# A change to a kernel

A Trainium2 kernel in raw Bass. Each change is traced through the code before it is run; then its result is given, and at the end why.

## The inputs

From the reference program:

~~~python
D_MODEL = 1024
BATCH = 1
SEQ = 256
DEPTH = 2
N_META = 16
CHUNK = 128
D_MIX = D_MODEL
RET_HEADS = 4
RET_DK = 128
RET_DV = 128
RET_WIDTH = RET_HEADS * RET_DV
RET_THETA = 10000.0
DIFF_HEADS = 4
DIFF_D = 64
DIFF_DV = 2 * DIFF_D
DIFF_WIDTH = DIFF_HEADS * DIFF_DV
ROPE_THETA = 500000.0
ROPE_DIMS = DIFF_D // 4
D_FF = 2816
EPS = 1e-6
IN_SIZES = (
    RET_HEADS * RET_DK,
    RET_HEADS * RET_DK,
    RET_WIDTH,
    RET_WIDTH,
    DIFF_HEADS * 2 * DIFF_D,
    DIFF_HEADS * 2 * DIFF_D,
    DIFF_WIDTH,
)
D_IN = sum(IN_SIZES)
DEPTH_2 = 1
GRID_W = 64
CTX_LEN = 256
HEAD_DIM = 64
A_WIDTH = D_MODEL // 4
A_HEADS = A_WIDTH // HEAD_DIM
A_CHUNK = 128
B_WIDTH = D_MODEL // 2
B_HEADS = B_WIDTH // HEAD_DIM
B_KV_HEADS = 2
B_GROUP = B_HEADS // B_KV_HEADS
B_KV_WIDTH = B_KV_HEADS * HEAD_DIM
Q_BLOCK = 128
ROPE_AXIS_DIM = HEAD_DIM // 2
ROPE_BASE = 10000.0
C_WIDTH = D_MODEL // 4
C_HEADS = C_WIDTH // HEAD_DIM
C_CHUNK = 64
MIX_WIDTH = A_WIDTH + B_WIDTH + C_WIDTH
def setup_inputs(seed=0):
    out = dict(first_inputs(seed))
    for name, value in second_inputs(seed + 1).items():
        if name != "x":
            out[name + "_2"] = value
    return out
def setup_inputs(seed=0):
    import zlib
    import numpy as np
    out = dict(_drawn_inputs(seed))
    spreads = {}
    factors = {'ctx_2': 3.681,
     'norm1_w_2': 8.0,
     'b_s_2': 8.0,
     'q_norm_w_2': 8.0,
     'k_norm_w_2': 8.0,
     'hgrn_norm_w_2': 8.0,
     'norm2_w_2': 6.037,
     'b_grp_2': 7.973,
     'b_exp_2': 26.775}
    for name, (base, spread) in spreads.items():
        noise = np.random.default_rng([zlib.crc32(name.encode()), seed]).standard_normal(out[name].shape)
        drawn = base * np.exp(spread * noise) if base else spread * noise
        out[name] = __import__('jax').numpy.asarray(drawn.astype(out[name].dtype))
    for name, factor in factors.items():
        out[name] = (out[name] * factor).astype(out[name].dtype)
    return out
~~~

## The kernel

This version passes the check below. Parts that the changes do not touch are left out, as marked.

~~~python
import math
from contextlib import ExitStack
import numpy as np
import concourse.bass as bass
from concourse import mybir
P = 128
D = 1024
C = D // P
META, SEQ = 16, 256
T = META + SEQ
DEPTH = 2
FF = 2816
F = FF // P
HEADS = 4
BLOCKS = [(0, 16), (16, 128), (144, 128)]
QUERIES = [(16, 128), (144, 128)]
# ... lines 17 to 19 left out
SLOT = 2048
NS = 7
SPLITS = 4
GU_SLOTS, DOWN_SLOTS = F, F // 2
IN_SLOTS, OUT_SLOTS = 14, C
# ... lines 25 to 31 left out
ARENA = 20304
# ... lines 33 to 42 left out
FILLS = []
# ... lines 44 to 51 left out
FILL = {key: m for m, key in enumerate(FILLS)}
HALVES = [(m, k) for m, key in enumerate(FILLS) if key[0] in ("ffn", "in", "out") for k in range(2)]
HALF_AT = {key: HALVES.index((m, 0)) for m, key in enumerate(FILLS) if key[0] in ("ffn", "in", "out")}
# ... lines 55 to 58 left out
TILES = ["dq0", "dk0", "dq1", "dk1", "dq2", "dk2", "dv0", "dv1", "dv2", "dv3", "dq3", "dk3", "rq0", "rk0", "rv0", "rv1",
# ... lines 60 to 63 left out
ROPE = {x: i for i, x in enumerate(x for x, t in enumerate(TILES) if t[1] in "qk")}
VALUE = {x: i for i, x in enumerate(x for x, t in enumerate(TILES) if t[1] == "v")}
GATE = {x: i for i, x in enumerate(x for x, t in enumerate(TILES) if t[1] == "g")}
TILE_BANK = [0, 1, 2, 3, 4, 6, 7, 0, 1, 3, 4, 6] + [7, 6] * 8
# ... lines 68 to 94 left out
PASSES = 256 // CAP
CTX = 256
KEYS = SEQ + CTX
# ... lines 98 to 104 stand in the diff
    at = 0
    for name, n in items:
        table[name] = (at, n)
# ... lines 108 to 115 left out
N_CON = _columns(CON, [
    ("ones", P), ("eps", 1), ("one", 1), ("eps2", 1),
# ... lines 118 to 121 left out
def constants():
# ... lines 123 to 125 left out
        at, n = CON[name]
# ... lines 127 to 145 left out
    parts = []
# ... lines 147 to 173 left out
def build(nc, stream_ffn, stream_in, stream_out, stream_mod, stream_in2, stream_out2, stream_expert,
# ... lines 175 to 177 left out
    with ExitStack() as ctx:
# ... lines 179 to 183 left out
        ring_at = nc.sbuf_base - 4 * 12 * SLOT
        arena = sb("arena", [P, ARENA])
        arena_at = nc.sbuf_base - 4 * ARENA
# ... lines 187 to 190 left out
        ps = ctx.enter_context(nc.psum_tensor("ps", [P, 8, 512], fp32))
# ... lines 192 to 212 left out
        def slot(s, *shape):
            return cut(ring, s * SLOT, *shape)
        def parts(name, byte, *shape):
            n = int(np.prod(shape))
            return cut(nc.alloc_sbuf_tensor_at(name, [P, n], f32r, offset=byte), 0, *shape)
        rest = 3 * C * T
        h = cut(arena, 0, C, T)
        x_hi = parts("x_hi", arena_at + 4 * C * T, C, T)
        x_lo = parts("x_lo", arena_at + 4 * 2 * C * T, C, T)
        w_split = [parts(f"w_split{b}", ring_at + 4 * (NS + b) * SLOT, 2, C, P) for b in range(SPLITS)]
        X_AT = (NS + SPLITS) * SLOT
        m = layout(ring, X_AT, [("rv", 3, 512), ("rstd", T)])
        rv, rstd = m["rv"], m["rstd"]
# ... lines 226 to 234 left out
        t_tables, t_cos, t_swap, vT, e_buf, rot = (m[x] for x in ("tables", "cos", "swap", "vT", "e", "rot"))
        gated = cut(arena, rest + 4 * T, HEADS, T)
        mix_sq, rgate = rot, rot
# ... lines 238 to 241 left out
        dv, aT_buf, first_mixed, sT = m["dv"], m["aT"], m["first"], m["sT"]
# ... lines 243 to 252 left out
        slot_full = [sem(f"slot_full{s}") for s in range(NS)]
        raw_done = sem("raw_done")
        hi_ready, split_ready, split_used = sem("hi_ready"), sem("split_ready"), sem("split_used")
        hid_ready, hid_hi_ready, hid_split_ready = sem("hid_ready"), sem("hid_hi_ready"), sem("hid_split_ready")
        h_ready, x_hi_ready, x_split_ready = sem("h_ready"), sem("x_hi_ready"), sem("x_split_ready")
        sq_ready, sq_summed, sumsq_ready, std_ready = (sem(x) for x in ("sq_ready", "sq_summed", "sumsq_ready", "std_ready"))
        gate_ready, gate_act_ready, gate_up_used = sem("gate_ready"), sem("gate_act_ready"), sem("gate_up_used")
        y_ready = sem("y_ready")
        sq_folded, swap_ready, rot_ready, vT_ready, rg_scaled, rg_ready = (
            sem(x) for x in ("sq_folded", "swap_ready", "rot_ready", "vT_ready", "rg_scaled", "rg_ready"))
# ... lines 263 to 273 left out
        at_z, at_k, at_t1 = C * T, C * T + 4 * KEYS, C * T + 8 * KEYS + SEQ
# ... lines 275 to 284 left out
        m = layout(ring, NS * SLOT, [("qraw", 4, SEQ), ("qsin", 4, SEQ), ("qcos", 4, SEQ), ("qsq", 4, SEQ), ("kraw", KEYS), ("ksq", KEYS),
# ... lines 286 to 290 left out
        m = layout(ring, X_AT, [("S", 8, P), ("va", 2, SEQ), ("mix", 2, 2, P)])
        S_acc, mlp_v, mlp_mix = m["S"], m["va"], m["mix"]
        m = layout(ring, X_AT, [("acc", SEQ), ("one_sq", SEQ), ("f2", C, P)])
        ctx_acc, ctx_sq, f2eps = m["acc"], m["one_sq"], m["f2"]
        last_sum = cut(ring, X_AT + 2 * SEQ + C * P, SEQ)
# ... lines 296 to 299 left out
        m = layout(arena, at_t1, [("oh", 2, SEQ), ("ohsq", 2, SEQ), ("ohstd", 2 * SEQ)])
        oh, oh_sq, oh_std = m["oh"], m["ohsq"], m["ohstd"]
# ... lines 302 to 307 stand in the diff
                                          ("turned", SEQ), ("zeros", SEQ)])
        xs, e_act, e_hid, hidT, sel, sel_gate, turned_gate, zeros = (
# ... lines 310 to 312 left out
        selT = parts("selT", arena_at + 4 * at_selT, SEQ)
        ye_hi, ye_lo = parts("ye_hi", arena_at, D), parts("ye_lo", arena_at + 4 * D, D)
# ... lines 315 to 345 left out
        new_full = iter([sem(f"big_full{b}") for b in range(2 * RING_SLOTS - NS - 2)])
# ... lines 347 to 355 left out
        f2_ready, spread_ready, ctx_sq_ready, ctx_summed, ctx_std_ready, ctx_scaled, ctx_ready = (
            sem(x) for x in ("f2_ready", "spread_ready", "ctx_sq_ready", "ctx_summed", "ctx_std_ready", "ctx_scaled", "ctx_ready"))
# ... lines 358 to 375 left out
        y2_ready, out2_done, x2_ready, sq3_ready, std3_ready, r3_ready = (
            sem(x) for x in ("y2_ready", "out2_done", "x2_ready", "sq3_ready", "std3_ready", "r3_ready"))
        logits_ready, gmax_ready, gates_exp_ready, top_ready, chosen_ready, ranks_ready, most_ready = (
            sem(x) for x in ("logits_ready", "gmax_ready", "gates_exp_ready", "top_ready", "chosen_ready", "ranks_ready", "most_ready"))
# ... lines 380 to 423 left out
        N_PAIRS = 2 * len(HEAD_PAIRS)
        Y2_ALL = 2 + N_PAIRS
# ... lines 426 to 428 left out
        def pair_factors(x, p):
            a, _, i = pair_of(p)
# ... lines 431 to 436 left out
        ident, ones, half_ones = K("ident"), K("ones"), K("half_ones")
# ... lines 438 to 441 left out
        def half_of(n):
            m, k = HALVES[n]
# ... lines 444 to 449 stand in the diff
        RET_SWAP = [i ^ 1 for i in range(32)]
        DIFF_SWAP = [i + 8 if i < 8 else i - 8 if i < 16 else i for i in range(32)]
        block = ctx.enter_context(nc.Block())
        @block.sync
        def _(sp):
            sp.dma_start(V("norms"), vectors[:, 0:6 * C]).then_inc(h_loaded, 16)
            sp.dma_start(h[:, 0:2], h_first[:, 0:2]).then_inc(h_loaded, 16)
            sp.dma_start(slot(0, SLOT)[:, 0:QUARTER], stream_ffn[0, 0, :, 0:QUARTER]).then_inc(quarter_loaded[0], 16)
            sp.dma_start(h[:, 2:4], h_first[:, 2:4]).then_inc(h_next_loaded, 16)
            sp.dma_start(slot(0, SLOT)[:, QUARTER:HALF], stream_ffn[0, 0, :, QUARTER:HALF]).then_inc(quarter_loaded[1], 16)
            sp.dma_start(h[:, 4:], h_first[:, 4:]).then_inc(h_rest_loaded, 16)
            sp.dma_start(slot(0, SLOT)[:, HALF:], stream_ffn[0, 0, :, HALF:]).then_inc(slot_full[0], 16)
            def source(key):
# ... lines 463 to 465 left out
            def projection(l, x, s):
                name, hd = TILES[x][:2], int(TILES[x][2])
                if name[1] == "q":
                    at = IN_AT[name[0]]
                    both = stream_in[l, at:at + 4].rearrange("(k j) p (i n) -> j i p k n", k=2, i=2)[hd // 2, hd % 2]
                    sp.dma_start(slot(s, 2, HALF), both).then_inc(slot_full[s], 16)
                elif name[1] == "v":
                    at = IN_AT[name[0]] + 4
                    for i in range(2):
                        for half in range(2):
                            rows = stream_in[l, at + half].rearrange("p (c h n) -> h p c n", c=4, h=HEADS)[hd + i]
                            sp.dma_start(slot(s, 2, 2, 4, P)[:, i, half], rows).then_inc(slot_full[s], 16)
                else:
                    sp.dma_start(slot(s, SLOT), stream_in[l, 12 + hd // 2]).then_inc(slot_full[s], 16)
            def projection2(name, s):
                by_tile = stream_in2.rearrange("q p (i c n) -> q i p c n", i=2, c=C)
                if name == "k":
                    for kv in range(2):
                        sp.dma_start(slot(s, C, 2, 64)[:, :, kv], by_tile[IN2_AT["k"], kv][:, :, 0:64]).then_inc(slot_full[s], 16)
                elif name in ("q01", "q23"):
                    for kv in range(2):
                        for j in range(2):
                            rows = by_tile[IN2_AT["q01"] + kv, int(name == "q23")][:, :, 64 * j:64 * j + 64]
                            sp.dma_start(slot(s, 2, C, 2, 64)[:, j, :, kv], rows).then_inc(slot_full[s], 16)
                else:
                    n = C * P if name == "av" else SLOT
                    sp.dma_start(slot(s, SLOT)[:, 0:n], stream_in2[IN2_AT[name], :, 0:n]).then_inc(slot_full[s], 16)
            for m, key in enumerate(FILLS):
                if m >= NS:
                    before = FILLS[m - NS]
                    if before in HALF_AT:
                        sp.wait_ge(split_ready, HALF_AT[before] + 3)
# ... lines 498 to 513 left out
                elif key[0] == "out":
                    both = stream_out[key[1], 2 * key[2]:2 * key[2] + 2].rearrange("o p n -> p o n")
                    sp.dma_start(slot(m % NS, 2, D), both).then_inc(slot_full[m % NS], 16)
                elif key[0] == "in2":
                    projection2(key[1], m % NS)
                elif key[0] == "out2":
                    both = stream_out2[2 * key[1]:2 * key[1] + 2].rearrange("o p n -> p o n")
                    sp.dma_start(slot(m % NS, 2, D), both).then_inc(slot_full[m % NS], 16)
                else:
                    src = source(key)
                    sp.dma_start(slot(m % NS, SLOT)[:, :src.shape[-1]], src).then_inc(slot_full[m % NS], 16)
# ... lines 525 to 538 left out
            def experts(pass_):
                for (unit, q), freed in zip(units(RING_SLOTS, 2 * RING_SLOTS), [None] + units(0, RING_SLOTS)):
# ... lines 541 to 545 left out
                    part = slice(q * BIG_HALF, (q + 1) * BIG_HALF)
# ... lines 547 to 552 left out
                with sp.Fori(2, TURNS) as i:
                    for unit in range(2 * RING_SLOTS):
                        whole(pass_, i, unit, True)
# ... lines 556 to 562 stand in the diff
            for u, b in ((0, 0), (1, 0), (1, 1)):
# ... lines 564 to 570 stand in the diff
            sp.wait_ge(most_ready, 1)
            with sp.If(sp.value_load(most[0:1, 0:1], min_val=0, max_val=SEQ) > CAP):
                with sp.Fori(1, PASSES) as pass_:
# ... lines 574 to 584 left out
        def _(pe):
            pe.wait_ge(mod_ready, 1)
            for _ in range(WARM):
                pe.matmul(ps[:, 7, 0:512], warm[:, 0:P], warm[:, 0:512], start=True, stop=True)
            def raw_slot(key, *shape):
                m = FILL[key]
                pe.wait_ge(slot_full[m % NS], full_count(m))
                return cut(ring, m % NS * SLOT, *shape)
            def norm_sum(n):
                pe.wait_ge(consts_loaded, 16)
                pe.wait_ge(sq_summed, n + 1)
                pe.matmul(ps[:, 7, 0:T], ones, (mix_sq if n % 3 == 1 else ffn_sq)[:, 0], start=True, stop=True).then_inc(sumsq_ready, 1)
            def product(to, w, k, hi, lo, first, last_):
                pe.matmul(to, w[:, 0, k], hi, start=first, stop=False)
                pe.matmul(to, w[:, 0, k], lo, start=False, stop=False)
                return pe.matmul(to, w[:, 1, k], hi, start=False, stop=last_)
            def split_half(n):
                pe.wait_ge(split_ready, n + 2)
                return w_split[n % SPLITS]
            def first_of_all(n0):
                for k in range(2):
                    w = w_split[0] if k == 0 else split_half(n0 + k)
                    for c in range(C):
                        if k == 0:
                            pe.wait_ge(x_split_ready, c + 1)
                            pe.wait_ge(split_ready, c // 4 + 1)
                        last = product(ps[:, k, 0:T], w, c, x_hi[:, c], x_lo[:, c], c == 0, c == C - 1)
                    last.then_inc(split_used, 1)
            def first_two(n, n0, banks, t=0):
                both = [split_half(n0), split_half(n0 + 1)]
                for c in range(C):
                    pe.wait_ge(x_split_ready, n * C + c + 1)
                    for k in range(2):
                        last = product(ps[:, banks[k], 0:T - t], both[k], c, x_hi[:, c, t:T], x_lo[:, c, t:T], c == 0, c == C - 1)
                        if c == C - 1:
                            last.then_inc(split_used, 1)
            def features(n, bank, t=0):
# ... lines 622 to 624 left out
                last.then_inc(split_used, 1)
# ... lines 626 to 685 left out
            def mixer(l, n):
# ... lines 687 to 689 left out
                def evicted(x):
                    if x in ROPE:
                        pe.wait_ge(swap_ready, l * ROTATED + ROPE[x] + 1)
                    elif x in VALUE:
                        pe.wait_ge(vT_ready, l * 2 * HEADS + VALUE[x] + 1)
                    else:
                        pe.wait_ge(rg_scaled, h0 + GATE[x] + 1)
# ... lines 697 to 705 left out
                def scores(u):
                    hd, t = divmod(u, 2)
                    t0, nt = QUERIES[t]
                    pe.wait_ge(rot_ready, l * ROTATED + 2 * hd + 2)
# ... lines 710 to 725 left out
                def turn(u):
                    pe.wait_ge(attn_ready, u0 + u + 1)
                    pe.wait_ge(turned_out, TURN_NO["a", l, u] - 1)
                    if u == 8:
                        last = pe.transpose(ps[0:META, 2, 0:P], e_buf[:, 0, 0, 0:META], ident)
                    else:
                        for b, (b0, _) in enumerate(BLOCKS[:u % 2 + 2]):
                            last = pe.transpose(ps[:, 2, b * P:b * P + P], e_buf[:, u % 2, 0, b0:b0 + P], ident)
                    last.then_inc(turned, 1)
                def values(u):
# ... lines 736 to 741 left out
                    if u == 8:
                        for hd in range(HEADS):
                            q = slice(32 * hd, 32 * hd + 32)
# ... lines 745 to 752 stand in the diff
                    pe.wait_ge(rot_ready, l * ROTATED + 2 * HEADS + 2 * hd + 2)
                    if hd == 0:
# ... lines 755 to 759 left out
                    last = pe.matmul(ps[0:META, 4, 416:448], k[:, 2 * P:T], q[:, 240:T], start=True, stop=True)
                    last.then_inc(ret_scores_ready, 1)
                def ret_values(hd):
                    cols = slice(hd * P, hd * P + P)
                    pe.wait_ge(turned_out, TURN_NO["v", l, HEADS + hd])
                    pe.wait_ge(ret_decayed, h0 + hd + 1)
                    last_rows = slice(32 * hd, 32 * hd + 32)
# ... lines 767 to 784 left out
                def steps(x):
# ... lines 786 to 812 left out
                        turn_back(ret_at + 1, 5, head_of(1))
                    if x % 2 == 1 and 0 <= (x - 3) // 2 < MOD_MIX:
# ... lines 815 to 821 stand in the diff
                        evicted(x - 1 - TILE_BANK[:x][::-1].index(bank))
                    w = split_half(n0 + x)
# ... lines 824 to 830 stand in the diff
                def out_part(o, chunks, first=False, last_=False):
                    w = w_split[(out0 + o) % SPLITS]
                    for c in chunks:
                        last = product(ps[:, OUT_BANK[o], 0:T - tok], w, c, y_hi[:, c, tok:T], y_lo[:, c, tok:T], first and c == 4, last_ and c == chunks[-1])
                    if last_:
                        last.then_inc(split_used, 1)
# ... lines 837 to 865 left out
            pe.wait_ge(spread_ready, 1)
# ... lines 867 to 887 left out
            pe.wait_ge(sq_summed, 3 * DEPTH + 1)
            pe.matmul(ps[:, 1, 0:SEQ], ones, last_sum, start=True, stop=True).then_inc(last_summed, 1)
# ... lines 890 to 1045 left out
            def values2(p):
# ... lines 1047 to 1050 left out
                else:
                    pe.wait_ge(y2_ready, 2 + max(p - 1, 0))
# ... lines 1053 to 1066 left out
            w = raw_slot(("in2", "av"), C, P)
# ... lines 1068 to 1071 left out
            for p in range(N_PAIRS):
# ... lines 1073 to 1075 left out
                if p >= 1:
                    values2(p - 1)
# ... lines 1078 to 1109 stand in the diff
            for b in range(4):
                if b == 3:
                    pe.wait_ge(gmax_ready, 1)
# ... lines 1113 to 1116 left out
            pe.matmul(ps[:, 4, E:2 * E], ones, R["chosen"][:, 0], start=False, stop=True).then_inc(ranks_ready, 1)
            pe.matmul(ps[:, 5, 0:2 * E], ones, chosen, start=True, stop=True).then_inc(ranks_ready, 1)
# ... lines 1119 to 1232 left out
        def _(act):
# ... lines 1234 to 1260 left out
            def deviation(n, bank, to):
# ... lines 1262 to 1264 left out
                nc.scalar.activation(to, ps[:, bank, 0:T], ACT.Sqrt, bias=eps, scale=1.0 / D).then_inc(std_ready, 1)
            def ffn(f, n):
# ... lines 1267 to 1269 left out
                if f == 0:
                    for k in range(2):
# ... lines 1272 to 1274 left out
                        nc.scalar.activation(w_split[0][:, 0, part], half_of(0)[:, part], ACT.Copy).then_inc(hi_ready, 1)
# ... lines 1276 to 1292 left out
                def hidden_hi(i):
                    act.wait_ge(hid_ready, f * F + i + 1)
                    if i >= HID_SPLITS:
                        act.wait_ge(split_used, down + i - HID_SPLITS + 1)
                    nc.scalar.activation(hid_hi[:, i % HID_SPLITS, t:T], hid[:, i, t:T], ACT.Copy).then_inc(hid_hi_ready, 1)
                for j in range(F):
                    if f == 2 * DEPTH - 1 and j == CTX_AT:
                        act.wait_ge(ctx_summed, 1)
                        nc.scalar.activation(ctx_r, ps[:, 2 * (j % 4) + 1, 0:SEQ], ACT.Copy).then_inc(ctx_std_ready, 1)
# ... lines 1302 to 1317 left out
            def mod_evac(batch):
                act.wait_ge(raw_done, RAW_AT["mod", min(MOD_SLOTS, (batch + 1) * MOD_MIX) - 1] + 1)
                nc.scalar.activation(mod_row, ps[:, 5, 256:512], ACT.Copy).then_inc(mod_row_ready, 1)
            def mixer(l, n):
                n0, u0, h0, d0 = HALF_AT["in", l, 0], 9 * l, HEADS * l, 10 * l
                units = UNITS_OF[l]
# ... lines 1324 to 1329 stand in the diff
                    nc.scalar.activation(to[:, first:first + 2, cols], ps[:, 2, first * P:first * P + 2 * P].rearrange("p (b d) -> p b d", b=2),
                                         ACT.Copy).then_inc(turned_out, 1)
                def exponentials(u):
# ... lines 1333 to 1335 left out
                    n_keys = META if u == 8 else sum(QUERIES[u % 2])
# ... lines 1337 to 1340 left out
                def turn(u):
# ... lines 1342 to 1344 left out
                    if u == 8:
                        last = nc.scalar.activation(aT_buf[0:META, 0, 0], ps[0:META, 2, 0:P], ACT.Copy)
# ... lines 1347 to 1350 left out
                def evacuate(u):
# ... lines 1352 to 1354 left out
                    source = ps[:, 3, t * P:t * P + P]
                    nc.scalar.activation(to, source, ACT.Copy)
                    nc.scalar.activation(source, source, ACT.Square, accum_out=o_ss[:, u:u + 1]).then_inc(o_evac, 1)
# ... lines 1358 to 1360 left out
                def diff_hi(n_, to, source):
                    act.wait_ge(back_ready, d0 + n_ + 1)
                    nc.scalar.activation(to, source, ACT.Identity, scale=sub_w[:, l:l + 1]).then_inc(y_hi_ready, 1)
                def diff_head_hi(hd):
                    diff_hi(hd, y_hi[:, 4 + hd, META:T], ps[:, 3, 0:256])
                def ret_hi(hd):
                    act.wait_ge(ret_gated, l * 5 + RET_ORDER[hd] + 1)
                    nc.scalar.activation(y_hi[:, hd, 0:256], gated[:, hd, 0:256], ACT.Copy).then_inc(y_hi_ready, 1)
                def gates(which):
                    for i in which:
                        act.wait_ge(rg_scaled, h0 + i + 1)
                        nc.scalar.activation(rgate[:, i], rgate[:, i], ACT.Silu).then_inc(rg_ready, 1)
# ... lines 1373 to 1454 left out
            nc.scalar.activation(flat(hg), ps[:, 1, 0:512], ACT.Copy).then_inc(proj2_evac, 1)
# ... lines 1456 to 1462 left out
            nc.scalar.activation(flat(zv[:, 0:2]), ps[:, 2, 0:512], ACT.Copy).then_inc(proj2_evac, 1)
            act.wait_ge(kd_turned, 1)
            for i in range(2):
                nc.scalar.activation(flat(kdT[:, 4 * i:4 * i + 4]), ps[:, i, 0:512], ACT.Copy).then_inc(kdT_ready, 1)
# ... lines 1467 to 1469 left out
            nc.scalar.activation(flat(zv[:, 2:4]), ps[:, 3, 0:512], ACT.Copy).then_inc(proj2_evac, 1)
# ... lines 1471 to 1473 left out
            nc.scalar.activation(flat(state), ps[:, 2, 0:SEQ], ACT.Copy).then_inc(state_ready, 1)
# ... lines 1475 to 1479 left out
            nc.scalar.activation(S_cross.rearrange("p h i d t -> p h (i d t)"), ps[:, 6:8, 0:512], ACT.Copy).then_inc(cross_ready, 1)
# ... lines 1481 to 1490 left out
            for hh in range(2):
                rows = slice(64 * hh, 64 * hh + 64)
# ... lines 1493 to 1498 stand in the diff
                nc.scalar.activation(flat(aq[:, j:j + 2]), ps[:, b, 0:512], ACT.Identity, scale=V("qn")).then_inc(proj2_evac, 1)
# ... lines 1500 to 1506 stand in the diff
                a, b, i = pair_of(p)
                act.wait_ge(s2_max_ready, p + 1)
# ... lines 1509 to 1511 left out
                for hh, head in enumerate((a, b)):
# ... lines 1513 to 1518 left out
            tile_done("av")
            nc.scalar.activation(flat(av), ps[:, 6, 0:512], ACT.Copy).then_inc(proj2_evac, 1)
# ... lines 1521 to 1540 stand in the diff
            for t in range(2):
                last = nc.scalar.activation(R["gexp"][:, t], R["lg"][:, t, 0:GROUPS], ACT.Exp, bias=R["ngmax"][:, t:t + 1],
                                            accum_out=R["gsum"][:, t:t + 1])
# ... lines 1544 to 1551 left out
            def pair(n, more_pairs=True):
# ... lines 1553 to 1557 left out
                nc.scalar.activation(hidT, ps[:, 4, 0:FE].rearrange("p (f s) -> p f s", s=P), ACT.Copy).then_inc(hidT_ready, 1)
# ... lines 1559 to 1600 left out
        def _(dve):
# ... lines 1602 to 1657 left out
            def ffn(f, n):
# ... lines 1659 to 1684 left out
                def hidden_lo(i):
                    dve.wait_ge(hid_hi_ready, f * F + i + 1)
                    nc.vector.tensor_tensor(hid_lo[:, i % HID_SPLITS, t:T], hid[:, i, t:T], hid_hi[:, i % HID_SPLITS, t:T].bitcast(fp32),
                                            ALU.subtract).then_inc(hid_split_ready, 1)
                for j in range(F):
                    if j >= 2:
                        weights_lo(n0 + 2 * j + (6 if j < F - 1 else 5))
                    bank = 2 * (j % 4)
                    dve.wait_ge(split_used, n0 + 2 * j + 1)
                    nc.vector.tensor_tensor(gate_act[:, j % 4, t:T], ps[:, bank, 0:T - t], rstd[:, t:T], ALU.mult).then_inc(gate_ready, 1)
                    dve.wait_ge(split_used, n0 + 2 * j + 2)
                    nc.vector.tensor_tensor(hid[:, j, t:T], ps[:, bank + 1, 0:T - t], rstd[:, t:T], ALU.mult).then_inc(gate_up_used, 1)
# ... lines 1697 to 1711 left out
                for o in range(C):
                    if o < C - 1:
                        dve.wait_ge(y_ready, f * (C - 1) + o + 1)
                    else:
                        dve.wait_ge(split_used, down + F)
# ... lines 1717 to 1730 left out
            def mixer(l, n):
                n0, u0, h0, d0 = HALF_AT["in", l, 0], 9 * l, HEADS * l, 10 * l
# ... lines 1733 to 1738 left out
                deviation(n)
                for i, name in enumerate(("diff_cos", "diff_sin", "ret_cos", "ret_sin")):
                    nc.vector.tensor_tensor(t_tables[:, i], K(name), rstd, ALU.mult)
# ... lines 1742 to 1754 stand in the diff
                            dve.wait_ge(turned, TURN_NO["v", l, i - 2])
                        nc.vector.tensor_tensor(vT[:, i % 2], source, rstd, ALU.mult).then_inc(vT_ready, 1)
# ... lines 1757 to 1763 stand in the diff
                    else:
                        dve.wait_ge(scores_ready, 8 * l + u + 1)
                        source = ps[:, 0:2, 0:sum(QUERIES[u % 2])]
                    if l == 0 and u < 8 and u % 2 == 0:
                        rows = slice(16 * u, 16 * u + 32)
                        nc.vector.tensor_copy(m_scores[rows], ps[rows, 0:2, 144:160])
                    nc.vector.tensor_reduce(s_max[:, u % 2], source, AX.X, ALU.max)
                    dve.drain()
                    nc.vector.tensor_scalar(neg_max[:, u % 2], s_max[:, u % 2], -(64.0 ** -0.5), None, ALU.mult).then_inc(max_ready, 1)
                def combine(u):
                    n_keys = META if u == 8 else sum(QUERIES[u % 2])
                    k = slice(u % 2, u % 2 + 1)
# ... lines 1776 to 1790 left out
                def decayed(hd):
# ... lines 1792 to 1796 left out
                    nc.vector.tensor_tensor(sT[0:META, 416:448], ps[0:META, 4, 416:448], decay[0:META, 416:448], ALU.mult).then_inc(ret_decayed, 1)
# ... lines 1798 to 1811 left out
                def last_centre():
# ... lines 1813 to 1817 left out
                    nc.vector.tensor_scalar(first_mixed[:, 1], first_mixed[:, 1], mv[:, 8, 0:1], None, ALU.subtract).then_inc(ret_centred, 1)
# ... lines 1819 to 2043 left out
            nc.vector.tensor_tensor(flat(y2[:, 0:2]), flat(mlp_u), mlp_mix.rearrange("p a b c -> p (a b c)"), ALU.mult).then_inc(y2_ready, 1)
# ... lines 2045 to 2049 left out
            nc.vector.tensor_tensor(y2[:, 6:8], oh, hg, ALU.mult).then_inc(y2_ready, 1)
# ... lines 2051 to 2063 left out
            def mixed2(p):
                a, b, i = pair_of(p)
                dve.wait_ge(pv2_ready, p + 1)
                for head in (a, b):
                    rows = slice(64 * (head % 2), 64 * (head % 2) + 64)
                    last = nc.vector.tensor_copy(y2[rows, 2 + head // 2, i * P:i * P + P], ps[rows, 6 + p % 2, 0:P])
                last.then_inc(y2_ready, 1)
# ... lines 2071 to 2082 left out
            for p in range(2, N_PAIRS):
                max2(p)
                shift2(p)
                if p >= 4:
                    mixed2(p - 4)
# ... lines 2088 to 2100 stand in the diff
            for t in range(2):
                nc.vector.scalar_tensor_tensor(R["lg"][:, t], ps[:, 3, t * (GROUPS + E):(t + 1) * (GROUPS + E)], std3[:, 2 * t:2 * t + 1], brow,
# ... lines 2103 to 2205 left out
            def rows_rest(n):
                for half in range(2):
                    part = slice(512 * half, 512 * half + 512)
                    dve.wait_ge(ye_hi_ready, 2 * n + (half + 1))
                    nc.vector.scalar_tensor_tensor(ye_lo[:, part], ps[:, 6 + half, 0:512], slot_gate, ye_hi[:, part].bitcast(fp32),
                                                   ALU.mult, ALU.subtract).then_inc(ye_ready, 1)
# ... lines 2212 to 2248 left out
        def _(pool):
            def sum_squares(n, sq):
# ... lines 2251 to 2258 left out
                last.then_inc(sq_summed, 1)
            def rotate(l, i):
# ... lines 2261 to 2275 stand in the diff
                pool.wait_ge(factor_ready, 2 * l + 1)
                normalise(4, 0)
# ... lines 2278 to 2305 left out
            nc.gpsimd.tensor_copy(f2eps, f2.unsqueeze(2).to_broadcast([P, C, P])).then_inc(spread_ready, 1)
            nc.gpsimd.tensor_copy(sh2b, mod[:, SH2, 0].unsqueeze(2).to_broadcast([P, C, P])).then_inc(spread_ready, 1)
            nc.gpsimd.tensor_tensor(wr2, w_r, a2.unsqueeze(2).to_broadcast([P, C, GROUPS + E]), ALU.mult).then_inc(spread_ready, 1)
# ... lines 2309 to 2313 left out
            last.then_inc(sq_summed, 1)
            pool.wait_ge(proj2_evac, TILE2["k"])
            nc.gpsimd.tensor_tensor(k_cos, ak[:, 0:SEQ], K("axial_cos"), ALU.mult).then_inc(cos_ready, 1)
            for n, name in enumerate(("q01", "q23")):
                two = slice(2 * n, 2 * n + 2)
                pool.wait_ge(proj2_evac, TILE2[name])
                nc.gpsimd.tensor_tensor(q_cos[:, two], aq[:, two], K("axial_cos").unsqueeze(1).to_broadcast([P, 2, SEQ]), ALU.mult).then_inc(cos_ready, 1)
            for p in range(N_PAIRS):
                pool.wait_ge(rsum_ready, p + 1)
                part = ae_of[p % AHEAD][:, 1]
                nc.gpsimd.tensor_scalar(part, part, a_rsum[:, p % AHEAD, 1:2], None, ALU.mult).then_inc(p2b_ready, 1)
# ... lines 2325 to 2330 stand in the diff
            for o in range(2):
                pool.wait_ge(out_scaled, OUT_BEFORE + o + 1)
# ... lines 2333 to 2340 left out
def lay_out(x, meta_tokens, ffn1_norm, ffn1_w_gate, ffn1_w_up, ffn1_w_down, mix_norm, w_in, ret_gn_w, diff_subln_w,
# ... lines 2342 to 2346 left out
    ffn = np.empty((2 * DEPTH, GU_SLOTS + DOWN_SLOTS, P, SLOT), f)
    for l in range(DEPTH):
        for i, (g, u, d) in enumerate(((ffn1_w_gate, ffn1_w_up, ffn1_w_down), (ffn2_w_gate, ffn2_w_up, ffn2_w_down))):
# ... lines 2350 to 2380 left out
    out2 = np.ascontiguousarray(tiles(w_out_2[0], C, C).reshape(OUT_SLOTS, P, D))
# ... lines 2382 to 2388 left out
        at, n = VEC[name]
# ... lines 2390 to 2424 left out
~~~

## The check

Each version is built for the chip and then run in the instruction-level simulator with its race detector on. The run must end, and the outputs must be finite and agree with the reference within bounds. A version can fail by a data race, a semaphore race, a deadlock, NaN or inf, wrong values, a read of memory that it has not written, or a refusal by the build. The simulator fills memory that was never written with NaN and refuses most reads of bytes that still belong to an earlier tile.

## Change 1, to the kernel above

~~~diff
--- before.py
+++ after.py
@@ -98,7 +98,9 @@
 GRID = 64
 HEAD_PAIRS = [(0, 5), (1, 4), (2, 7), (3, 6)]
 CTX_AT = 14
-OUT2_ORDER = [0, 1, 6, 7, 2, 3, 4, 5]
+OUT2_GROUPS = [slice(0, 2), slice(6, 8), slice(2, 5, 2), slice(3, 6, 2)]
+OUT2_ORDER = [c for g in OUT2_GROUPS for c in range(C)[g]]
+OUT2_BUFFERS = 3
 LEVELS = [64, 32, 16, 8, 4, 2, 1]
 VEC = {}
 def _columns(table, items):
@@ -302,6 +304,11 @@
         ae_of = [cut(arena, at_z, 2, KEYS), cut(arena, at_z + 2 * KEYS, 2, KEYS), lev[:, 0].rearrange("p (h s) -> p h s", h=2)]
         aeT_of = [cut(arena, at_G, 2, 4, P), cut(arena, at_sq + 4 * SEQ, 2, 4, P)]
         x2, y2 = cut(arena, at_z, C, SEQ), cut(arena, at_k, C, SEQ)
+        y2_lo, y2_hi = parts("y2_lo", arena_at + 4 * at_k, C, SEQ), parts("y2_hi", arena_at + 4 * (at_k + C * SEQ), C, SEQ)
+        at_o2 = X_AT - C * P
+        o2_hi = [parts(f"o2_hi{b}", ring_at + 4 * (at_o2 + b * C * P), C, P) for b in range(OUT2_BUFFERS)]
+        o2_lo = [parts(f"o2_lo{r}", ring_at + 4 * SLOT * (FILL["out2", r] % NS), 2, C, P) for r in range(C // 2)]
+        HALVES_DONE, STREAM_DONE = len(HALVES) + 1, 3 * DEPTH * C
         at_ex = at_k + BIG
         h2t, sq3 = cut(arena, at_ex, 2, D), cut(arena, at_ex, C, SEQ)
         m = layout(arena, at_ex + 2 * D, [("xs", C, P), ("act", FE), ("hid", FE), ("hidT", 4, P), ("sel", 2, 2, CAP), ("selg", 2, 2, CAP),
@@ -444,6 +451,8 @@
             return cut(ring, m % NS * SLOT + k * HALF, C, P)
         def window(f):
             return META if f == 2 * DEPTH - 1 else 0
+        def tile_window(l, x):
+            return META if l == DEPTH - 1 and TILES[x][1] in "qg" else 0
         def full_count(m):
             return 16 * sum(PIECES[m % NS:m + 1:NS])
         ROTATED = len(ROPE)
@@ -556,7 +565,7 @@
                 for unit, q in units(0, BIG_SLOTS):
                     again(pass_, TURNS, unit, q)
             sp.wait_ge(y2_ready, Y2_ALL)
-            for b in (2, 3, 4, 5):
+            for b in (2, 3, 4):
                 for q in range(2):
                     big(0, 0, b, q)
             sp.wait_ge(out2_done, 4)
@@ -564,7 +573,7 @@
                 for q in range(2):
                     big(u, u, b, q)
             sp.wait_ge(out2_done, 8)
-            for u, b in ((0, 1), (1, 2)):
+            for u, b in ((0, 1), (0, 5), (1, 2)):
                 for q in range(2):
                     big(u, u, b, q)
             experts(0)
@@ -745,8 +754,8 @@
                             last = pe.matmul(ps[q, 3, 0:P], aT_buf[0:META, 0, 0, q], dv[0:META, 0, hd * P:hd * P + P], start=True, stop=True)
                     else:
                         hd, t = divmod(u, 2)
-                        for b, (_, nb) in enumerate(BLOCKS[:t + 2]):
-                            last = pe.matmul(ps[:, 3, at:at + P], aT_buf[0:nb, t, b], dv[0:nb, b, hd * P:hd * P + P], start=b == 0, stop=b == t + 1)
+                        for b in range(t + 2):
+                            last = pe.matmul(ps[:, 3, at:at + P], aT_buf[:, t, b], dv[:, b, hd * P:hd * P + P], start=b == 0, stop=b == t + 1)
                     last.then_inc(pv_ready, 1)
                 def ret_scores(hd):
                     q, k = rot[:, 2 * hd], rot[:, 2 * hd + 1]
@@ -815,7 +824,7 @@
                         mod_rows(l * MOD_MIX + (x - 3) // 2)
                 first_two(n, n0, (0, 1))
                 for x in range(2, len(TILES)):
-                    bank = TILE_BANK[x]
+                    bank, t = TILE_BANK[x], tile_window(l, x)
                     if x == 6:
                         pe.wait_ge(std_ready, n + 1)
                     if bank in TILE_BANK[:x]:
@@ -824,7 +833,7 @@
                     for c in range(C):
                         if c == C // 2 and x in TURN_VALUES:
                             turn_values(TURN_VALUES[x])
-                        last = product(ps[:, bank, 0:T], w, c, x_hi[:, c], x_lo[:, c], c == 0, c == C - 1)
+                        last = product(ps[:, bank, t:T], w, c, x_hi[:, c, t:T], x_lo[:, c, t:T], c == 0, c == C - 1)
                     last.then_inc(split_used, 1)
                     steps(x)
                 tok, out0 = window(2 * l + 1), n0 + len(TILES)
@@ -1078,32 +1087,53 @@
                 if p >= 1 and p + 4 < N_PAIRS:
                     scores2(p + 4)
             values2(N_PAIRS - 1)
-            pe.wait_ge(y2_ready, Y2_ALL)
+            def out2_high(o, c, last_=False):
+                return pe.matmul(ps[:, o % 3, 0:SEQ], o2_lo[o // 2][:, o % 2, c], y2_hi[:, c], start=False, stop=last_)
+            def out2_low(o, c):
+                w = o2_hi[o % OUT2_BUFFERS][:, c]
+                pe.matmul(ps[:, o % 3, 0:SEQ], w, y2_hi[:, c], start=c == OUT2_ORDER[0], stop=False)
+                pe.matmul(ps[:, o % 3, 0:SEQ], w, y2_lo[:, c], start=False, stop=False)
+            pe.wait_ge(hi_ready, HALVES_DONE + 1)
+            for g in range(3):
+                pe.wait_ge(x_split_ready, STREAM_DONE + g + 1)
+                for c in range(C)[OUT2_GROUPS[g]]:
+                    out2_low(0, c)
+            pe.wait_ge(split_ready, HALVES_DONE + 1)
+            for c in OUT2_ORDER[:6]:
+                out2_high(0, c)
             pe.matmul(ps[:, 3, 0:80], ident, zero, start=True, stop=False)
+            pe.wait_ge(x_split_ready, STREAM_DONE + 4)
+            for c in OUT2_ORDER[6:]:
+                out2_low(0, c)
+                last = out2_high(0, c, c == OUT2_ORDER[-1])
+            last.then_inc(out2_done, 1)
             def output2(o):
                 pe.wait_ge(x2_ready, o + 1)
                 for t in range(2):
                     tok = x2[:, o, t * P:t * P + P]
                     pe.matmul(ps[:, 3, t * (GROUPS + E):(t + 1) * (GROUPS + E)], tok, wr2[:, o], start=False, stop=False)
                     pe.transpose(ps[:, 4 + 2 * t + o // 4, (o % 4) * P:(o % 4) * P + P], tok, ident)
-                pe.wait_ge(sq3_ready, o + 1)
+            def squares2(o, last_):
                 for t in range(2):
                     at = 2 * (GROUPS + E) + 2 * t
-                    last = pe.matmul(ps[:, 3, at:at + 2], sq3[:, o, t * P:t * P + P], ones[:, 0:2], start=False, stop=o == C - 1 and t == 1)
+                    last = pe.matmul(ps[:, 3, at:at + 2], sq3[:, o, t * P:t * P + P], ones[:, 0:2], start=False, stop=last_ and t == 1)
                 return last
-            pe.wait_ge(spread_ready, 3)
-            for r in range(C // 2):
-                w = raw_slot(("out2", r), 2, C, P)
-                for k in range(2):
-                    o = 2 * r + k
-                    if o >= 3:
-                        pe.wait_ge(x2_ready, o - 2)
-                    for n, c in enumerate(OUT2_ORDER):
-                        last = pe.matmul(ps[:, o % 3, 0:SEQ], w[:, k, c], y2[:, c], start=n == 0, stop=n == C - 1)
-                    last.then_inc(out2_done, 1)
-                    if o >= 1:
-                        output2(o - 1)
-            output2(C - 1).then_inc(logits_ready, 1)
+            for o in range(1, C):
+                if o >= 3:
+                    pe.wait_ge(x2_ready, o - 2)
+                pe.wait_ge(split_ready, HALVES_DONE + o + 1)
+                for n, c in enumerate(OUT2_ORDER):
+                    out2_low(o, c)
+                    last = out2_high(o, c, n == C - 1)
+                last.then_inc(out2_done, 1)
+                if o == 1:
+                    pe.wait_ge(spread_ready, 3)
+                output2(o - 1)
+            output2(C - 1)
+            pe.wait_ge(sq_summed, 3 * DEPTH + 2)
+            squares2(0, False)
+            pe.wait_ge(sq3_ready, C)
+            squares2(C - 1, True).then_inc(logits_ready, 1)
             pe.wait_ge(spread_ready, 4)
             for _ in range(KEEP_WARM):
                 pe.matmul(ps[:, 0, 0:512], ident16, zeros16, start=True, stop=True)
@@ -1324,6 +1354,8 @@
                 ret_at = 5 if l == 0 else 4
                 def values(i):
                     act.wait_ge(turned, TURN_NO["v", l, i])
+                    if i == 0:
+                        act.wait_ge(sq_summed, 3 * l + 2)
                     cols = slice(i % HEADS * P, i % HEADS * P + P)
                     to, few, first = (dv, 0, 1) if i < HEADS else (rv, 2, 0)
                     nc.scalar.activation(to[0:META, few, cols], ps[0:META, 2, few * P:few * P + P], ACT.Copy)
@@ -1493,6 +1525,14 @@
                 nc.scalar.activation(flat(oh[rows]), ps[rows, 6 + hh, 0:512], ACT.Copy)
             act.drain()
             nc.scalar.activation(oh_sq, oh, ACT.Square).then_inc(o2_sq_ready, 1)
+            def out2_hi(o):
+                m = FILL["out2", o // 2]
+                act.wait_ge(slot_full[m % NS], full_count(m))
+                nc.scalar.activation(o2_hi[o % OUT2_BUFFERS], slot(m % NS, 2, C, P)[:, o % 2], ACT.Copy).then_inc(hi_ready, 1)
+            def y2_high(g):
+                nc.scalar.activation(y2_hi[:, OUT2_GROUPS[g]], y2[:, OUT2_GROUPS[g]], ACT.Copy).then_inc(x_hi_ready, 1)
+            out2_hi(0)
+            out2_hi(1)
             def q_tiles(name, b, j):
                 tile_done(name)
                 nc.scalar.activation(flat(q_sq[:, j:j + 2]), ps[:, b, 0:512], ACT.Square)
@@ -1500,7 +1540,12 @@
             q_tiles("q01", 1, 0)
             act.wait_ge(heads_summed, O_SUM)
             nc.scalar.activation(oh_std, ps[:, 4, 0:512], ACT.Sqrt, bias=eps, scale=1.0 / 64).then_inc(heads_std_ready, 1)
+            act.wait_ge(y2_ready, 1)
+            out2_hi(2)
             q_tiles("q23", 5, 2)
+            act.wait_ge(y2_ready, 2)
+            y2_high(0)
+            y2_high(1)
             act.wait_ge(heads_summed, Q_SUM)
             nc.scalar.activation(q_std, ps[:, 4, 0:16], ACT.Sqrt, bias=eps, scale=1.0 / 64).then_inc(heads_std_ready, 1)
             def exp2(p):
@@ -1521,20 +1566,27 @@
             for p in range(N_PAIRS):
                 if p + 2 < N_PAIRS:
                     exp2(p + 2)
+                if p == N_PAIRS - 2:
+                    act.wait_ge(y2_ready, 2 + N_PAIRS // 2)
+                    y2_high(2)
                 act.wait_ge(p2_turned, p + 1)
                 if p >= 2:
                     act.wait_ge(pv2_ready, p - 1)
                 for hh in range(2):
                     last = nc.scalar.activation(aeT_of[p % 2][:, hh].rearrange("p t q -> p (t q)"), ps[:, 4 + hh, 0:512], ACT.Copy)
                 last.then_inc(p2T_ready, 1)
-            act.wait_ge(r3_ready, 1)
+            act.wait_ge(y2_ready, Y2_ALL)
+            y2_high(3)
             nc.scalar.activation(std3[:, 0:1], one, ACT.Sqrt)
             for o in range(C):
+                if o + OUT2_BUFFERS < C:
+                    act.wait_ge(out2_done, o + 1)
+                    out2_hi(o + OUT2_BUFFERS)
                 act.wait_ge(x2_ready, o + 1)
                 nc.scalar.activation(sq3[:, o], x2[:, o], ACT.Square).then_inc(sq3_ready, 1)
             act.wait_ge(logits_ready, 1)
             nc.scalar.activation(std3, ps[:, 3, 2 * (GROUPS + E):2 * (GROUPS + E) + 4], ACT.Sqrt, bias=eps, scale=1.0 / D).then_inc(std3_ready, 1)
-            act.wait_ge(r3_ready, 2)
+            act.wait_ge(r3_ready, 1)
             nc.scalar.activation(h2t[:, 0], ps[:, 4:6, :].rearrange("p b n -> p (b n)"), ACT.Identity, scale=std3[:, 0:1])
             nc.scalar.activation(h2t[:, 1], ps[:, 6:8, :].rearrange("p b n -> p (b n)"), ACT.Identity, scale=std3[:, 2:3]).then_inc(h2t_ready, 1)
             act.wait_ge(gmax_ready, 1)
@@ -1742,13 +1794,14 @@
                 dve.drain()
                 def evict(x):
                     dve.wait_ge(split_used, n0 + x + 1)
-                    source = ps[:, TILE_BANK[x], 0:T]
+                    t = 0 if x < 2 else tile_window(l, x)
+                    source = ps[:, TILE_BANK[x], t:T]
                     if x in ROPE:
                         i = ROPE[x]
                         if i >= 2:
                             dve.wait_ge(rot_ready, l * ROTATED + i - 1)
-                        nc.vector.tensor_tensor(t_cos[:, i % 2], source, t_tables[:, 0 if i < 8 else 2], ALU.mult)
-                        nc.vector.stream_shuffle(t_swap[:, i % 2], source, DIFF_SWAP if i < 8 else RET_SWAP).then_inc(swap_ready, 1)
+                        nc.vector.tensor_tensor(t_cos[:, i % 2, t:T], source, t_tables[:, 0 if i < 8 else 2, t:T], ALU.mult)
+                        nc.vector.stream_shuffle(t_swap[:, i % 2, t:T], source, DIFF_SWAP if i < 8 else RET_SWAP).then_inc(swap_ready, 1)
                     elif x in VALUE:
                         i = VALUE[x]
                         if i >= 2:
@@ -1757,7 +1810,7 @@
                     else:
                         i = GATE[x]
                         dve.wait_ge(ret_scores_ready, h0 + 1 + i // 2)
-                        nc.vector.tensor_tensor(rgate[:, i], source, rstd, ALU.mult).then_inc(rg_scaled, 1)
+                        nc.vector.tensor_tensor(rgate[:, i, t:T], source, rstd[:, t:T], ALU.mult).then_inc(rg_scaled, 1)
                 def greatest(u):
                     if u == 8:
                         source = m_scores
@@ -2088,13 +2141,30 @@
                 weights2(p - 1)
             mixed2(N_PAIRS - 4)
             weights2(N_PAIRS - 1)
-            for p in range(N_PAIRS - 3, N_PAIRS):
-                mixed2(p)
-            dve.sem_inc(r3_ready, 1)
+            def out2_lo(o):
+                to = o2_lo[o // 2][:, o % 2]
+                dve.wait_ge(hi_ready, HALVES_DONE + o + 1)
+                nc.vector.tensor_tensor(to, to.bitcast(fp32), o2_hi[o % OUT2_BUFFERS].bitcast(fp32), ALU.subtract).then_inc(split_ready, 1)
+            def y2_low(g):
+                to = y2_lo[:, OUT2_GROUPS[g]]
+                dve.wait_ge(x_hi_ready, STREAM_DONE + g + 1)
+                nc.vector.tensor_tensor(to, y2[:, OUT2_GROUPS[g]], y2_hi[:, OUT2_GROUPS[g]].bitcast(fp32), ALU.subtract).then_inc(x_split_ready, 1)
+            y2_low(0)
+            mixed2(N_PAIRS - 3)
+            y2_low(1)
+            mixed2(N_PAIRS - 2)
+            y2_low(2)
+            mixed2(N_PAIRS - 1)
+            out2_lo(0)
+            y2_low(3)
+            out2_lo(1)
+            out2_lo(2)
             for o in range(C):
                 dve.wait_ge(out2_done, o + 1)
                 nc.vector.scalar_tensor_tensor(x2[:, o], ps[:, o % 3, 0:SEQ], mod[:, G1, 0][:, o:o + 1], raw2[:, o],
                                                ALU.mult, ALU.add).then_inc(x2_ready, 1)
+                if o + OUT2_BUFFERS < C:
+                    out2_lo(o + OUT2_BUFFERS)
             dve.wait_ge(std3_ready, 1)
             nc.vector.reciprocal(std3, std3).then_inc(r3_ready, 1)
             dve.drain()
@@ -2261,15 +2331,19 @@
                 pool.wait_ge(swap_ready, l * ROTATED + i + 1)
                 if i >= 8:
                     pool.wait_ge(scores_ready, 8 * l + 2 * ((i - 8) // 2) + 2)
-                nc.gpsimd.tensor_tensor(t_swap[:, i % 2], t_swap[:, i % 2], t_tables[:, 1 if i < 8 else 3], ALU.mult)
+                x = next(x for x in ROPE if ROPE[x] == i)
+                t = 0 if x < 2 else tile_window(l, x)
+                nc.gpsimd.tensor_tensor(t_swap[:, i % 2, t:T], t_swap[:, i % 2, t:T], t_tables[:, 1 if i < 8 else 3, t:T], ALU.mult)
                 pool.drain()
-                nc.gpsimd.tensor_tensor(rot[:, i % 8], t_cos[:, i % 2], t_swap[:, i % 2], ALU.add).then_inc(rot_ready, 1)
+                nc.gpsimd.tensor_tensor(rot[:, i % 8, t:T], t_cos[:, i % 2, t:T], t_swap[:, i % 2, t:T], ALU.add).then_inc(rot_ready, 1)
             def normalise(head, unit):
                 for t in range(2):
                     part = mixed[:, head, t * P:t * P + P]
                     last = nc.gpsimd.tensor_scalar(part, part, dev[:, unit + t:unit + t + 1], None, ALU.mult)
                 last.then_inc(normed, 1)
             def mixer(l):
+                pool.wait_ge(split_used, HALF_AT["in", l, 0] + 1)
+                nc.gpsimd.memset(dv[:, 0], 0.0)
                 sum_squares(3 * l + 1, mix_sq)
                 for i in range(12):
                     rotate(l, i)
@@ -2325,6 +2399,11 @@
             pool.wait_ge(y2_ready, Y2_ALL)
             nc.gpsimd.memset(zeros, 0.0)
             nc.gpsimd.memset(selT.bitcast(fp32), 0.0).then_inc(spread_ready, 1)
+            for o in range(1, C - 1):
+                pool.wait_ge(sq3_ready, o + 1)
+                last = nc.gpsimd.tensor_tensor(sq3[:, 0], sq3[:, 0], sq3[:, o], ALU.add)
+                pool.drain()
+            last.then_inc(sq_summed, 1)
             pool.wait_ge(x2_ready, C)
             nc.gpsimd.memset(ye_hi.bitcast(fp32), 0.0)
             nc.gpsimd.memset(ye_lo.bitcast(fp32), 0.0).then_inc(ye_ready, 2)
~~~

### Trace

1. Hunks, in order.
 - Constants: `OUT2_GROUPS`, `OUT2_ORDER`, `OUT2_BUFFERS = 3`.
 - Buffers: `y2_lo` over `y2`, `y2_hi` at `at_k + C*SEQ`, `o2_hi[0..2]` from `X_AT - C*P`, `o2_lo[r]` over the raw out2 slots; bases `HALVES_DONE`, `STREAM_DONE`.
 - `tile_window`: 16 for q and g tiles of layer 1.
 - SP: big (0,5) moves from `y2_ready` to `out2_done` 8.
 - PE `values`: block 0 now uses all 128 rows of `aT_buf` and `dv`.
 - PE tiles, DVE `evict`, Pool `rotate`: columns t:T.
 - PE out2: three products per chunk, squares split off into `squares2`.
 - ACT: `sq_summed` wait before the first `dv` write; `out2_hi`, `y2_high`; `r3_ready` 2 becomes 1.
 - DVE: `out2_lo`, `y2_low`; `sem_inc(r3_ready)` removed.
 - Pool: memset of `dv[:, 0]`; sum of `sq3` slices 0..6 with a new `sq_summed`.

2. Group indices. `range(8)[0:2]` = 0,1; `[6:8]` = 6,7; `[2:5:2]` = 2,4; `[3:6:2]` = 3,5. The order is [0,1,6,7,2,4,3,5], each chunk once. `mixed2` writes chunk `2 + head // 2`: pairs (0,5),(1,4) give 2,4 and (2,7),(3,6) give 3,5. If `pair_of` takes two steps per head pair, as `N_PAIRS = 2*len(HEAD_PAIRS)` suggests, group 2 is complete after pairs 0..3, i.e. `y2_ready` 2+4 = 6, the value ACT waits for. Group 3 waits 10 = `Y2_ALL`.

3. Semaphore bases. `split_half(n)` waits `n + 2`, and half 0 increments twice, so the old total is len(HALVES)+1 = `HALVES_DONE`. `x_split_ready` is waited at `n*C + c + 1` for six norms, total 48 = 3*DEPTH*C. `sq_summed` stood at 3*DEPTH+1 = 7 for `last_sum`; the new increment makes 8, the `3 * DEPTH + 2` of PE. All agree.

4. Does `o2_hi` fit? at_o2 = 11*2048 - 1024 = 21504, plus 3072 = 24576 = 12*2048, exactly the ring end. `o2_hi[1]` covers `S_acc` (1024 words from X_AT); `o2_hi[2]` covers `va` and `mix` (512+512). The last holds `mlp_mix`, read by the DVE instruction that makes `y2_ready` 1; ACT waits for that before `out2_hi(2)`. `out2_hi(1)` follows the evacuation of `oh` from banks 6 and 7; the readers of `S_acc` are left out, as is the content of the last 1024 words before X_AT. Nothing printed shows a live reader there.

5. Does `y2_hi` hit live data? It spans 4224+2048 = 6272 to 8320. `at_t1` = 2176+4096+256 = 6528, so `oh` is 6528..7040, `oh_sq` to 7552, `oh_std` to 8064. Chunk 1 (6528..6784) lies on `oh`, chunk 6 (7808..8064) on `oh_std`. ACT waits `y2_ready` 2, incremented by `y2[:, 6:8] = oh * hg`, the last use of `oh`. That closes those overlaps. `at_G` and `at_sq` are left out.

6. SP loads against the new buffers. The order of loads fits bigs of two ring slots: b=2,3,4 are slots 4..9, ending at 20480, below 21504; b=5 is slots 10,11, which contain `o2_hi`, and now waits `out2_done` 8. b=0 after `out2_done` 4 needs out2 rows 0,1; `o2_lo[0]`, `o2_lo[1]` are read only for o = 0..3. The exact address map is left out, but the moved load matches it.

7. Attention tail, can it lock? DVE: `weights2(7)`, `y2_low(0)` needs `x_hi_ready` 49, given by ACT before the pairs. `mixed2(5)` gives `y2_ready` 8, which `values2(7)` wants (2+6). ACT at p=6 waits `y2_ready` 6 = `mixed2(3)`, inside DVE's loop at p=7, needing `pv2_ready` 4 and exponentials issued by ACT at p=5 or before. `y2_low(2)` needs 51, given at p=6. `mixed2(7)` gives 10, ACT then `y2_high(3)`; DVE meanwhile does `out2_lo(0)` (hi long ready) and then `y2_low(3)`. No cycle.

8. PE for o=0: start on c=0 into bank 0, low products for 0,1,6,7,2,4 after x_split 49..51, high after `split_ready` HD+1, then bank 3 is zeroed, then 3,5 and stop. Bank 0 and bank 3 held scores; `values2(7)` came after the last exponentials, so their readers are finished.

9. out2 loop. o=1: waits HD+2; o=3: needs `out2_lo(3)`, after DVE's x2 write 0, which needs `hi_ready` HD+4, ACT's `out2_hi(3)` after `out2_done` 1. o=7: `out2_lo(7)` after x2 write 4, `out2_hi(7)` after `out2_done` 5. Could ACT overwrite a hi buffer that DVE still reads? `out2_done` o+1 comes from a matmul that waited for `split_ready` HD+o+1, so `out2_lo(o)` has read it. In-place `o2_lo` writes half o%2 after ACT has read that same half (`hi_ready`), and the DMA was awaited through `slot_full`. Closed.

10. Squares. Pool adds `sq3` 1..6 into slice 0, waiting `sq3_ready` o+1 (2..7), with a drain between. PE reads slice 0 after `sq_summed` 8 and slice 7 after `sq3_ready` 8: all eight counted once. `h2t` aliases `sq3`, but ACT writes it after `logits_ready`. `r3_ready` now counts only the reciprocal, so 1 is right; the dummy Sqrt into `std3` follows `Y2_ALL`, which the last `mixed2` gives just as the old increment did.

11. Block 0 with 128 rows. `turn` transposes e_buf columns 0:128 into all 128 rows, finite weights for keys 0..127. `dv[16:128, 0]` must be zero: Pool's memset writes all rows, ACT rewrites rows 0:16 after `sq_summed` 3l+2, whose increment is later in Pool's queue; the Trainium skill (GPSIMD engine) has each core serve its own partitions in order, and completion needs all eight cores, so the memset is finished. Zero times finite adds nothing. The ACT copy for u < 8 is left out.

12. Does delaying `sum_squares` lock PE? Pool waits `split_used` n0+1, from `first_two`, which waits only for `x_split_ready` and `split_ready`. The norm's sum goes to bank 7, guarded at `x == 6`, which fits a `norm_sum` inside `steps`; its call is left out.

13. Layer-1 windows. x=0 is computed full in `first_two` and both `evict` and `rotate` use t=0. For rq heads, `rot` columns 0:16 keep older data; if retention scores read them they belong to tokens 0..15. Are they ever unwritten? `rot` is `mix_sq`, all C by T of it written by ACT's `squares` each layer, so finite. Normalising is per token partition, and `out_part` reads only tok:T = 16:272. Silu over whole `rgate[:, i]` reads the same initialised columns, ordered through `ret_scores_ready` and `rg_scaled`. Diff queries begin at column 16. Closed.

14. Operands: Pool touches only SBUF; each new DVE subtract has SBUF inputs starting at partition 0; matmuls have 256 output columns in one bank.

15. No printed line yields a fault. The riskiest access is ACT writing `y2_hi` over `oh` and `oh_std`, closed by `act.wait_ge(y2_ready, 2)`; the remaining doubt is the unseen layouts under `o2_hi[0]` and `y2_hi`. The forecast is a pass.

Verdict before the run: it passes the check (chance of passing: 75 in 100).

### Result

The version read memory that it had not written, or went out of bounds.

~~~text
RuntimeError: Attempt to read data for sbuf tensor o2_lo0_64 (id: 27) accessed memory that's potentially conflicting with
  - ring (line 182, 
~~~

## Trying a fix

The message refuses a read through `o2_lo0_64` (id 27), because its bytes potentially conflict with `ring`, declared at line 182; the rest is cut. The DMAs of the out2 rows fill `slot(m % NS, 2, D)`, a view of `ring`. `o2_lo[r]` is a separate tensor placed by `parts` over that slot. Its first access is `out2_lo(0)`, and there `to.bitcast(fp32)` is an input before anything was written through `o2_lo[0]`, so the bytes still belong to `ring`. The order of events is sound: `hi_ready` follows `slot_full`. Only the name is wrong. The repair must read the raw half through `ring`, as `out2_hi` does, and write through `o2_lo`. Mending `out2_lo` covers all four rows; `y2_low` already reads `y2` and writes `y2_lo`.

~~~diff
--- before.py
+++ after.py
@@ -2145,5 +2145,6 @@
                 to = o2_lo[o // 2][:, o % 2]
                 dve.wait_ge(hi_ready, HALVES_DONE + o + 1)
-                nc.vector.tensor_tensor(to, to.bitcast(fp32), o2_hi[o % OUT2_BUFFERS].bitcast(fp32), ALU.subtract).then_inc(split_ready, 1)
+                raw = slot(FILL["out2", o // 2] % NS, 2, C, P)[:, o % 2]
+                nc.vector.tensor_tensor(to, raw, o2_hi[o % OUT2_BUFFERS].bitcast(fp32), ALU.subtract).then_inc(split_ready, 1)
             def y2_low(g):
                 to = y2_lo[:, OUT2_GROUPS[g]]
~~~

The subtract now reads the bytes through the tensor that the DMA wrote, and the matmuls read `o2_lo` only after that subtract has written it. Addresses, counts and waits stay as they were. The output covers its own input exactly, under another name, as in `y2_low`. Two risks remain: an ownership check that takes the whole span of the stepped groups 2 and 3, and a fault in the later out2 or squares stages that the first one hid. Chance of passing: 72 in 100.

The patched version passed the check.

The run confirms the cause: with the raw weights read through `ring`, the whole check passes, so neither risk of the forecast came true. The patched version was not run on a chip. The patch moves the same bytes and computes the same difference as before, so it only quiets the check. It adds no wait and gives up no part of the change; the printed code shows no second place to mend.

## Why change 1 failed

The check's own statement covers the case: most reads of bytes that still belong to an earlier tile are refused, whatever the semaphores order. Before the change the out2 matmuls took their weights through `raw_slot`, which cuts `ring`, so the name read was the name that the DMA wrote.

A chip has only addresses, so the same subtraction would give the same values there; this is checker only (not run on a chip).

The trace in hindsight. Step 9 went wrong. It closed the in-place update with "the DMA was awaited through `slot_full`", which settles order and address but not which tensor name owns the bytes. Step 1 had already noted `o2_lo[r]` "over the raw out2 slots", and `parts` shows a new tensor made by `nc.alloc_sbuf_tensor_at`. Step 14 checked engines and partitions of the operands and again passed over the name. Step 15 was then false: it said that no printed line yields a fault and called the write of `y2_hi` the riskiest access, while the printed `to.bitcast(fp32)` was the fault.

Step 11's closure of the `dv` memset stands: the increment of `sq_summed` comes later in Pool's queue, each core takes its instructions in order, and completion needs all eight.

To carry over. Where a change lays a new tensor by address over a buffer filled under another name, check that each first read goes through the name that was written; a semaphore that orders the bytes does not transfer their ownership in this simulator.
